# A change to a kernel

A Trainium2 kernel in raw Bass. Each change is traced through the code before it is run; then its result is given, and at the end why.

## The inputs

From the reference program:

~~~python
D_MODEL = 1024
BATCH = 1
SEQ = 256
DEPTH = 2
HEAD_DIM = 64
ROPE_THETA = 10000.0
Q_BLOCK = 128
MLA_HEADS = 4
MLA_NOPE = 64
MLA_ROPE = 32
MLA_V = 64
MLA_Q_LORA = 256
MLA_KV_LORA = 128
MOBA_HEADS = 6
MOBA_BLOCK = 256
MOBA_TOPK = 3
MOBA_Q_CHUNK = 32
DIL_HEADS = 6
DIL_PAIRS = ((128, 1), (512, 4), (2048, 16))
MLA_W = MLA_HEADS * MLA_V
MOBA_W = MOBA_HEADS * HEAD_DIM
DIL_W = DIL_HEADS * HEAD_DIM
MIX_W = MLA_W + MOBA_W + DIL_W
SPLITS = (MLA_Q_LORA, MLA_KV_LORA, MLA_ROPE, 3 * MOBA_W, 3 * DIL_W)
N_IN = sum(SPLITS)
N_EXPERTS = 64
N_GROUPS = 8
EXP_PER_GROUP = N_EXPERTS // N_GROUPS
TOP_K = 2
D_EXPERT = 256
MOE_BLOCK = 128
ALPHA = (2 * DEPTH) ** 0.25
BETA = (8 * DEPTH) ** -0.25
LN_EPS = 1e-5
RMS_EPS = 1e-6
kernel_name = "hymba_mla_moba_dilated_grouped_moe"
_drawn_inputs = setup_inputs
def setup_inputs(seed: int = 0) -> dict:
    key = jax.random.key(seed)
    ks = jax.random.split(key, 17)
    def nrm(k, shape, scale):
        return jax.random.normal(k, shape, jnp.float32) * scale
    x = nrm(ks[0], (BATCH, SEQ, D_MODEL), 1.0)
    col = jnp.concatenate([
        jnp.ones((MLA_Q_LORA + MLA_KV_LORA + MLA_ROPE + 2 * MOBA_W,), jnp.float32),
        jnp.full((MOBA_W,), BETA, jnp.float32),
        jnp.ones((2 * DIL_W,), jnp.float32),
        jnp.full((DIL_W,), BETA, jnp.float32)])
    w_in = nrm(ks[1], (DEPTH, D_MODEL, N_IN), D_MODEL ** -0.5) * col
    mla_q_norm = 1.0 + nrm(ks[2], (DEPTH, MLA_Q_LORA), 0.02)
    mla_w_uq = nrm(ks[3], (DEPTH, MLA_Q_LORA, MLA_HEADS * (MLA_NOPE + MLA_ROPE)), MLA_Q_LORA ** -0.5)
    mla_kv_norm = 1.0 + nrm(ks[4], (DEPTH, MLA_KV_LORA), 0.02)
    kv_col = jnp.tile(jnp.concatenate([jnp.ones((MLA_NOPE,), jnp.float32), jnp.full((MLA_V,), BETA, jnp.float32)]), MLA_HEADS)
    mla_w_ukv = nrm(ks[5], (DEPTH, MLA_KV_LORA, MLA_HEADS * (MLA_NOPE + MLA_V)), MLA_KV_LORA ** -0.5) * kv_col
    w_out = nrm(ks[6], (DEPTH, MIX_W, D_MODEL), MIX_W ** -0.5 * BETA)
    ln1_g = 1.0 + nrm(ks[7], (DEPTH, D_MODEL), 0.02)
    ln1_b = nrm(ks[8], (DEPTH, D_MODEL), 0.02)
    router_w = nrm(ks[9], (D_MODEL, N_EXPERTS), D_MODEL ** -0.5)
    router_b = nrm(ks[10], (N_EXPERTS,), 0.01)
    moe_w1 = nrm(ks[11], (DEPTH, N_EXPERTS, D_MODEL, D_EXPERT), D_MODEL ** -0.5)
    moe_w3 = nrm(ks[12], (DEPTH, N_EXPERTS, D_MODEL, D_EXPERT), D_MODEL ** -0.5)
    moe_w2 = nrm(ks[13], (DEPTH, N_EXPERTS, D_EXPERT, D_MODEL), D_EXPERT ** -0.5 * BETA)
    ln2_g = 1.0 + nrm(ks[14], (DEPTH, D_MODEL), 0.02)
    ln2_b = nrm(ks[15], (DEPTH, D_MODEL), 0.02)
    return {"x": x, "w_in": w_in, "mla_q_norm": mla_q_norm, "mla_w_uq": mla_w_uq,
            "mla_kv_norm": mla_kv_norm, "mla_w_ukv": mla_w_ukv, "w_out": w_out,
            "ln1_g": ln1_g, "ln1_b": ln1_b, "router_w": router_w, "router_b": router_b,
            "moe_w1": moe_w1, "moe_w3": moe_w3, "moe_w2": moe_w2,
            "ln2_g": ln2_g, "ln2_b": ln2_b}
def setup_inputs(seed=0):
    import zlib
    import numpy as np
    out = dict(_drawn_inputs(seed))
    spreads = {}
    factors = {'mla_q_norm': 8.0, 'mla_kv_norm': 8.0}
    for name, (base, spread) in spreads.items():
        noise = np.random.default_rng([zlib.crc32(name.encode()), seed]).standard_normal(out[name].shape)
        drawn = base * np.exp(spread * noise) if base else spread * noise
        out[name] = __import__('jax').numpy.asarray(drawn.astype(out[name].dtype))
    for name, factor in factors.items():
        out[name] = (out[name] * factor).astype(out[name].dtype)
    return out
~~~

## The kernel

This version passes the check below. Parts that the changes do not touch are left out, as marked.

~~~python
import numpy as np
DEPTH, SEQ, DM = 2, 256, 1024
P = 128
NT = SEQ // P
ROPE_THETA = 10000.0
MLA_HEADS, NOPE, ROPE, VDIM = 4, 64, 32, 64
Q_LORA, KV_LORA = 256, 128
HEADS, HD = 6, 64
GW = HEADS * HD
N_IN = Q_LORA + KV_LORA + ROPE + 6 * GW
QK = NOPE + ROPE
DC = DM // P
NE, NG, EPG, FE, TOP_K = 64, 8, 8, 256, 2
BLK = 32
NB = P // BLK
BATCHES = NE // NB
MAX_ROUNDS = SEQ // BLK
ALPHA = (2 * DEPTH) ** 0.25
LN_EPS, RMS_EPS = 1e-5, 1e-6
NEG = -1e30
BIG = 2.0 ** 127
SK = P + SEQ
C0 = Q_LORA + KV_LORA + ROPE
W13, W2 = 2 * DC * FE, 2 * DM
IN_COLS = [(0, C0)] + [(C0 + i * GW, GW) for i in range(6)]
# ... lines 26 to 31 stand in the diff
    r = np.arange(P)
    parts["ident"] = np.eye(P)
    parts["before"] = (r[:, None] < r[None, :])
    parts["ones"] = np.ones((P, P))
    parts["fold"] = (r[:, None] % BLK == np.arange(BLK)[None, :])
    parts["slot"] = np.broadcast_to(1 + np.arange(BLK), (P, BLK))
    for name, dim in (("64", HD), ("32", ROPE)):
        inv = np.float32(ROPE_THETA) ** (-np.arange(0, dim, 2, dtype=np.float32) / np.float32(dim))
        ang = np.arange(SEQ, dtype=np.float32)[:, None] * inv.astype(np.float32)[None, :]
        for fn, v in (("cos", np.cos(ang)), ("sin", np.sin(ang)), ("nsin", -np.sin(ang))):
            parts[fn + name] = v.reshape(NT, P, dim // 2).transpose(1, 0, 2).reshape(P, -1)
    q = np.broadcast_to(r[:, None] + P, (P, SEQ))
    k = np.broadcast_to(np.arange(SEQ), (P, SEQ))
# ... lines 45 to 48 left out
    parts["thresholds"] = np.broadcast_to(BLK * np.arange(1, MAX_ROUNDS), (P, MAX_ROUNDS - 1))
# ... lines 50 to 55 left out
def program(nc, a, consts, const_at, out):
# ... lines 57 to 66 left out
    w2 = a["moe_w2"].rearrange("l e (p c) d -> (l e) p (c d)", c=2)
# ... lines 68 to 70 left out
    with ctx:
# ... lines 72 to 80 left out
        w2_mem = sb("w2_odd", NB * W2)
# ... lines 82 to 87 left out
        w2_slots = [w2_views(w2_even), w2_views(w2_mem)]
# ... lines 89 to 142 left out
        scatter = part(NT * P)
        gate, pos = [part(NT * NE).rearrange("p (t e) -> p t e", t=NT) for i in range(2)]
        eg, hn = partial[:, 0, 0:FE], partial[:, 0, FE:2 * FE]
        hT = partial[:, 1, 0:2 * P].rearrange("p (c s) -> p c s", c=2)
        y_rows = moe_mem[:, 2 * 2 * FE:2 * 2 * FE + DM]
# ... lines 148 to 160 left out
        def const(name, lo=0, hi=None):
# ... lines 162 to 170 left out
        stats = small[:, 20:56].rearrange("p (t i s) -> p t i s", t=NT, i=3)
# ... lines 172 to 181 left out
        bank = [ctx.enter_context(nc.psum_tensor(f"bank{i}", [P, 512], F)) for i in range(8)]
# ... lines 183 to 186 left out
        Y = [[bank[4 + 2 * t + n] for n in range(2)] for t in range(NT)]
        class Signal:
            def __init__(self, name, per_layer=0, start=0):
                self.sem, self.per_layer = ctx.enter_context(nc.semaphore(name)), per_layer
                self.start = start
# ... lines 192 to 194 left out
        x_loaded = [Signal(f"x_loaded{t}") for t in range(NT)]
        stored = Signal("stored")
        half_in = Signal("block_0_first_half_in", 16)
        block_in = [Signal(f"block_{b}_in", (32 if b else 16)) for b in range(7)]
        w_out_in = [Signal(f"w_out_half{h}_in", 16) for h in range(2)]
        mla_w_in = Signal("mla_weights_in", 8 * 16)
        ln_in = [Signal(f"ln{turn + 1}_scales_in", 2 * 16) for turn in range(2)]
        w13_in = [[Signal(f"w13_{parity}_in{k}") for k in range(NB)] for parity in ("even", "odd")]
        w2_in = [[Signal(f"w2_{parity}_in{k}") for k in range(NB)] for parity in ("even", "odd")]
# ... lines 204 to 229 left out
        first_mid, first_mid_sb = Signal("first_batch_mid", 1), Signal("first_batch_mid_sb", 1)
        gathered = Signal("gathered_first_half"), Signal("gathered_second_half")
        part_psum, part_dve, part_act = Signal("part_psum", start=2 * NB), Signal("part_dve"), Signal("part_act")
        gu_psum, eg_ok, hn_ok = Signal("gu_psum"), Signal("eg_ok"), Signal("hn_ok")
        gated_ok, scT_psum, scT_sb = Signal("gated_ok"), Signal("scT_psum"), Signal("scT_sb")
        hT_psum, hT_sb = Signal("hT_psum"), Signal("hT_sb")
# ... lines 236 to 247 stand in the diff
        def plain(eng):
            eng.sem_inc(passed.sem, 1)
        def batches_before(eng, base):
            return eng.snap(base, min_val=0, max_val=DEPTH * BATCHES * MAX_ROUNDS)
        def start_batches(eng, base, l):
            after(eng, l, routed, 1)
            plain(eng)
            m = eng.value_load(iters[0:1, 0:1], min_val=BATCHES - 2, max_val=BATCHES * MAX_ROUNDS - 2)
            return m, batches_before(eng, base)
        ln_gb = ln1_gb, ln2_gb
        def load_ln(eng, l, turn):
            for j, v in enumerate("gb"):
                eng.dma_start(ln_gb[turn][:, j, :], a[f"ln{turn + 1}_{v}"][l].partition_broadcast(P)
                              ).then_inc(ln_in[turn].sem, 16)
        block = ctx.enter_context(nc.Block())
        @block.sync
        def _(sp):
# ... lines 265 to 267 left out
            for l in range(DEPTH):
# ... lines 269 to 275 left out
                def load_w13(e, k, parity):
                    for m, w in enumerate((w1, w3)):
                        sp.dma_start(w13_slots[parity][k][:, m, :, :].rearrange("p c f -> p (c f)"),
                                     w[l * NE + e * NB + k]).then_inc(w13_in[parity][k].sem, 16)
                def load_w2(e, k, parity):
                    sp.dma_start(w2_slots[parity][k].rearrange("p c d -> p (c d)"),
                                 w2[l * NE + e * NB + k]).then_inc(w2_in[parity][k].sem, 16)
                b0 = batches_before(sp, base)
                sp.wait_ge(part_psum.sem, b0 * NB + (part_psum.start - NB))
                load_block(0)
                if l == 0:
# ... lines 287 to 292 stand in the diff
                                 source.rearrange("p (h d) -> p h d", h=MLA_HEADS)[:, :, dims]).then_inc(mla_w_in.sem, 16)
                for c in range(2):
                    uq = a["mla_w_uq"][l, c * P:(c + 1) * P, :]
                    load_latent(uq_plain[:, c, :], uq, slice(0, NOPE))
                    load_latent(uq_turned[:, c, :], uq, slice(NOPE, QK))
# ... lines 298 to 320 left out
                load_ln(sp, l, 0)
# ... lines 322 to 328 left out
                load_w2(1, 2, 1)
# ... lines 330 to 332 left out
                for k in range(3):
                    load_w2(0, k, 0)
# ... lines 335 to 337 left out
                load_w2(0, 3, 0)
# ... lines 339 to 342 left out
                load_w2(1, 1, 1)
                after(sp, l, z_psum, 2)
                load_w2(1, 0, 1)
                m, b0 = start_batches(sp, base, l)
                def load_first(j, back, e, parity):
                    for k in range(NB):
                        sp.wait_ge(part_psum.sem, (b0 + j) * NB + (part_psum.start + k + 1 - back))
                        plain(sp)
                        load_w13(e, k, parity)
                def load_batch(j, back, e, parity):
                    load_first(j, back, e, parity)
                    sp.wait_ge(y2_psum.sem, (b0 + j) + (y2_psum.start + 1 - back // NB))
# ... lines 355 to 358 left out
                load_w2(1, 3, 1)
                sp.wait_ge(y2_psum.sem, b0 + (2 + y2_psum.start + 1 - 2))
                plain(sp)
                for k in range(NB):
                    load_w2(2, k, 0)
                load_batch(3, 2 * NB, 3, 1)
                for k in range(NB):
                    load_w2(3, k, 1)
                with sp.Fori(4, m, 2) as j_even:
                    for parity in range(2):
                        j = j_even + parity
                        load_batch(j, 2 * NB, j & (BATCHES - 1), parity)
                        for k in range(NB):
                            load_w2(j & (BATCHES - 1), k, parity)
                load_batch(m, 2 * NB, BATCHES - 2, 0)
# ... lines 374 to 389 stand in the diff
                cols = slice(h * 512, (h + 1) * 512)
                sp.dma_start(x_out[:, t, cols], x[:, t, cols]).then_inc(stored.sem, 16)
            sp.wait_ge(stored.sem, 4 * 16)
        @block.gpsimd
        def _(pool):
# ... lines 395 to 398 left out
            for l in range(DEPTH):
                def powers(i, lo, n):
                    after(pool, l, pow_in, i + 1)
                    nc.gpsimd.tensor_tensor(rstd[:, lo:lo + n], ms[:, lo:lo + n], const("minus_half", 0, n),
# ... lines 403 to 409 left out
                def plink(ins):
                    steps[0] += 1
                    ins.then_inc(pool_step.sem, 1)
                    after(pool, l, pool_step, steps[0])
                def by_column(v, h):
                    return r_cols[:, v, 4 * h:4 * h + 4].unsqueeze(2).broadcast_to([P, 4, NE])
                def total(first, out):
                    plink(first)
                    a0 = fold_mem[0]
                    plink(pt(a0[:, 0:2, :], a0[:, 0:2, :], a0[:, 2:4, :], ALU.add))
                    return pt(out, a0[:, 0, :], a0[:, 1, :], ALU.add)
                for h in range(2):
                    last = pt(fold_mem[h], router[:, 4 * h:4 * h + 4, :], by_column(1, h), ALU.mult)
                plink(last)
                plink(total(pt(fold_mem[0], fold_mem[0], fold_mem[1], ALU.add), fold_mem[1][:, 0, :]))
                for h in range(2):
                    last = pt(router[:, 4 * h:4 * h + 4, :], router[:, 4 * h:4 * h + 4, :], by_column(0, h), ALU.mult)
                plink(last)
                total(pt(fold_mem[0], router[:, 0:4, :], router[:, 4:8, :], ALU.add), fold_mem[0][:, 0, :]).then_inc(sums_ok.sem, 1)
# ... lines 429 to 438 left out
                for h in range(2):
                    cols = slice(h * 512, (h + 1) * 512)
                    pt(x[:, 1, cols], x[:, 1, cols], ln1_gb[:, 1, cols], ALU.add).then_inc(x1_ready.sem, 1)
# ... lines 442 to 447 left out
            pt(x[:, 0, quarter], x[:, 0, quarter], ln2_gb[:, 0, quarter], ALU.mult).then_inc(pool_step.sem, 1)
            pool.wait_ge(pool_step.sem, DEPTH * POOL_STEPS + 1)
            pt(x[:, 0, quarter], x[:, 0, quarter], ln2_gb[:, 1, quarter], ALU.add).then_inc(out_pool.sem, 1)
        @block.tensor
        def _(pe):
            for sig in (part_psum, y2_psum, y_added):
                pe.sem_inc(sig.sem, sig.start)
            base = pe.alloc_register("pe_batches")
            pe.reg_mov(base, 0)
            mm = nc.tensor.matmul
            def keep_warm(n, where=bank[3]):
                for i in range(n):
                    mm(where[:, 0:P], ident, ident, start=True, stop=True)
# ... lines 461 to 465 left out
            for l in range(DEPTH):
                def transpose_x(t):
                    for h in range(2):
# ... lines 469 to 473 left out
                        for c in range(4):
                            to = bank[2 * h + c // 2] if l and t == 0 else bank[2 * t + h]
# ... lines 476 to 770 left out
                mm(rank[:, 0:NE], const("before"), key[:, 0, :], start=True, stop=True,
                   skip_group_check=True)
# ... lines 773 to 785 left out
                def gather_first(t):
                    nc_ = nrm[t].rearrange("p (d c) -> p c d", c=DC)
                    for c in range(DC):
                        to, o = (bank[2], c * P) if c < 4 else (bank[3], (c - 4) * P) if c < 6 else (rank, (c - 4) * P)
# ... lines 790 to 798 left out
                mm(rank[:, NE:2 * NE], const("before"), key[:, 1, :], start=False, stop=True,
                   skip_group_check=True).then_inc(rank_psum.sem, 1)
                for t in range(NT):
                    last = mm(bank[0][:, 2 * NE:3 * NE], const("ones"), key[:, t, :], start=t == 0, stop=t == 1)
# ... lines 803 to 807 left out
                def gather(b):
# ... lines 809 to 811 left out
                    for c in range(DC):
                        for t in range(NT):
                            last = mm(bank[2 + c // 4][:, c % 4 * P:(c % 4 + 1) * P], xc[:, t, c, :],
# ... lines 815 to 817 left out
                def batch(j, parity, last_of_all):
                    b = b0 + (j + parity)
                    pe.wait_ge(xg_dve.sem, b + 1)
                    for k in range(NB):
                        if last_of_all and k == NB - 1:
                            keep_warm(6)
                        pe.wait_ge(w13_in[parity][k].sem, (b0 + j) * 16 + 32)
                        w = w13_slots[parity][k]
                        if k >= 2:
                            pe.wait_ge((part_dve if k % 2 == 0 else part_act).sem, b * 2 + 1)
                        for c in range(DC):
# ... lines 829 to 831 left out
                            last = mm(bank[k % 2][BLK * q:BLK * (q + 1), :], xg[:, c, BLK * k:BLK * (k + 1)],
                                      w[:, :, c, :], start=c < 4, stop=c >= 4)
                        last.then_inc(part_psum.sem, 1)
                    pe.wait_ge(part_dve.sem, b * 2 + 2)
                    pe.wait_ge(part_act.sem, b * 2 + 2)
                    for k in range(NB):
                        last = mm(bank[0][BLK * k:BLK * (k + 1), :], const("fold"), partial[:, k, :],
                                  start=True, stop=True)
                    last.then_inc(gu_psum.sem, 1)
                    pe.wait_ge(gated_ok.sem, b + 1)
                    for t in range(NT):
                        last = nc.tensor.transpose(bank[1][:, t * P:(t + 1) * P], gated[:, t, :], ident)
                    last.then_inc(scT_psum.sem, 1)
# ... lines 845 to 909 stand in the diff
                    batch(j, 1, False)
                batch(m, 0, False)
                batch(m, 1, True)
                if l < DEPTH - 1:
                    keep_warm(4)
                pe.reg_add(base, base, m + 2)
        @block.vector
        def _(v):
            base = v.alloc_register("dve_batches")
            v.reg_mov(base, 0)
            tt, ts, stt = nc.vector.tensor_tensor, nc.vector.tensor_scalar, nc.vector.scalar_tensor_tensor
# ... lines 921 to 923 left out
            def link(ins):
                steps[0] += 1
                ins.then_inc(dve_step.sem, 1)
                v.wait_ge(dve_step.sem, steps[0])
            for l in range(DEPTH):
                def signal(ins, sig, n):
                    ins.then_inc(sig.sem, 1)
                    after(v, l, sig, n)
                def copy_xT(t):
# ... lines 933 to 938 left out
                    for h, cols in ((0, (0, 1)), (1, (0, 1))) if t == 0 else ((0, (0, 1, 2, 3)),):
                        after(v, l, xT_psum, 2 * t + h + 1)
                        for c in cols:
                            last = ts(xT[:, 4 * h + c, t * P:(t + 1) * P], bank[2 * h if t == 0 else 2][:, c * P:(c + 1) * P],
                                      n2_cols[:, 0, 4 * h + c:4 * h + c + 1], n2_cols[:, 1, 4 * h + c:4 * h + c + 1],
                                      ALU.mult, ALU.add)
                        last.then_inc(xT_dve.sem, 1)
                def finish_rows(t):
                    after(v, l, xT_psum, 2 * t + 2)
                    after(v, l - 1, ln_in[1], 32)
                    for v_, op in ((0, ALU.mult), (1, ALU.add)):
# ... lines 950 to 985 left out
                def weight_sum(p, n):
                    b00, b10 = [w_blk[2 * p + 1][:, half, :] for half in (lower, upper)]
                    b01, b11 = [w_blk[2 * p + 2][:, half, :] for half in (lower, upper)]
                    if n == 1:
                        after(v, l, block_in[2 * p + 1], 32)
                        after(v, l, block_in[2 * p + 2], 32)
                        ins = tt(t_sum[p][0], b01, b00, ALU.subtract)
                    elif n == 2:
                        ins = tt(t_sum[p][1], b11, t_sum[p][0], ALU.subtract)
                    elif n == 3:
                        ins = tt(b01, b11, b01, ALU.subtract)
                    else:
                        after(v, l, prod, 7 * p + 2)
                        ins = tt(b10, b10, t_sum[p][1], ALU.subtract)
# ... lines 1000 to 1022 left out
                ts(ms[:, 2:4], sumsq[:, 2:4], 1.0 / KV_LORA, RMS_EPS, ALU.mult, ALU.add).then_inc(pow_in.sem, 1)
# ... lines 1024 to 1049 left out
                def mask(n):
                    scale = (QK if n < MLA_HEADS else HD) ** -0.5
# ... lines 1052 to 1055 left out
                    for t, (lo, hi) in enumerate(((0, P), (P, SK))):
                        last = nc.vector.tensor_tensor_reduce(
                            out=probs[n % PROBS][:, lo:hi], in0=score_bank[n if n < MLA_HEADS else n % 2][:, lo:hi],
                            in1=const(mask, P if t == 0 else 0, SEQ),
                            scale=-scale, scalar=3e38, op0=ALU.add, op1=ALU.min,
# ... lines 1061 to 1123 left out
                stt(out=router, in0=bank[7][:, 0:NE].unsqueeze(1).broadcast_to([P, DC, NE]), scalar=-1.0 / DM, in1=router,
                    op0=ALU.mult, op1=ALU.add).then_inc(router_ok.sem, 1)
                nc.vector.tensor_copy(logit_bias, bank[7][:, NE:2 * NE]).then_inc(logit_bias_ok.sem, 1)
# ... lines 1127 to 1136 left out
                def moments(t, o, eps, parts=2):
                    link(nc.vector.bn_aggr(mean_var[:, t, :], stats[:, t, 0:parts, :].rearrange("p i s -> p (i s)")))
                    ts(ms[:, o:o + 1], mean_var[:, t, 1:2], eps, None, ALU.add).then_inc(pow_in.sem, 1)
# ... lines 1140 to 1146 left out
                def stretch(turn, t, ready, halves=(0, 1)):
                    o = 4 + 2 * turn + t
                    after(v, l, pow_out, 2 + 2 * turn + t)
                    for h in halves:
                        cols = slice(h * 512, (h + 1) * 512)
                        stt(out=x[:, t, cols], in0=x[:, t, cols], scalar=rstd[:, o:o + 1], in1=ln_gb[turn][:, 1, cols],
                            op0=ALU.mult, op1=ALU.add).then_inc(ready.sem, 1)
# ... lines 1154 to 1201 left out
                def weigh(e, b):
# ... lines 1203 to 1207 left out
                    ts(here, here, -float(BLK), None, ALU.add).then_inc(gated_ok.sem, 1)
# ... lines 1209 to 1234 left out
                b0 = batches_before(v, base)
                place(1).then_inc(chosen_ok.sem, 1)
                v.wait_ge(chosen_ok.sem, b0 + 1)
                after(v, l, rank_psum, 3)
                link(nc.vector.tensor_reduce(red[:, 0:1], bank[0][:, 2 * NE:3 * NE], X, ALU.max))
                link(ts(v1[:, 0, 0:MAX_ROUNDS - 1], const("thresholds"), red[:, 0:1], None, ALU.is_lt))
                link(nc.vector.tensor_reduce(red[:, 1:2], v1[:, 0, 0:MAX_ROUNDS - 1], X, ALU.add))
                signal(ts(iters[:, :], red[:, 1:2], float(BATCHES), float(BATCHES - 2), ALU.mult, ALU.add), routed, 1)
# ... lines 1243 to 1245 left out
                v.wait_ge(gathered[0].sem, b0 + 1)
                for c in range(4):
                    last = ts(xg[:, c, :], bank[2][:, c * P:(c + 1) * P], g_cols[:, 0, c:c + 1], g_cols[:, 1, c:c + 1],
                              ALU.mult, ALU.add)
                last.then_inc(xg_dve.sem, 1)
                v.wait_ge(gathered[1].sem, b0 + 1)
                after(v, l, first_mid_sb, 1)
                for c in (6, 7):
                    last = ts(xg[:, c, :], bank[1][:, (c - 4) * P:(c - 3) * P], g_cols[:, 0, c:c + 1],
                              g_cols[:, 1, c:c + 1], ALU.mult, ALU.add)
                last.then_inc(xg_act.sem, 1)
                m, b0 = start_batches(v, base, l)
                def batch(j, last_of_all, e_next, first=False):
                    b = b0 + j
# ... lines 1260 to 1262 left out
                    if not last_of_all and not first:
                        choose_next()
                    for k in (0, 2):
                        if k == 2:
                            after(v, l, x1_ready, 2)
                        v.wait_ge(part_psum.sem, b * NB + (part_psum.start + k + 1))
                        nc.vector.tensor_copy(partial[:, k, :], bank[k % 2][:, :]).then_inc(part_dve.sem, 1)
                        if first and k == 0:
                            stretch(0, 0, x0_ready, (1,))
                            weights(1)
# ... lines 1273 to 1315 stand in the diff
                batch(0, False, 1, first=True)
                with v.Fori(1, m) as j:
                    batch(j, False, (j + 1) & (BATCHES - 1))
                batch(m, False, BATCHES - 1)
                batch(m + 1, True, None)
                v.reg_add(base, base, m + 2)
                b1 = batches_before(v, base)
                def deviation(t):
# ... lines 1324 to 1342 stand in the diff
                    center(1, 1, lambda h: Y[1][h][:, :])
                    stretch(1, 1, out_dve)
                    stretch(1, 0, out_dve, (0,))
        @block.scalar
        def _(act):
            base = act.alloc_register("act_batches")
            act.reg_mov(base, 0)
            fn = nc.scalar.activation
            act.dma_start(CT[:, 0:P], consts[:, 0:P]).then_inc(ident_in.sem, 16)
            act.wait_ge(small_set.sem, 1)
            def copy(dst, src):
                return fn(dst, src, ACT.Copy)
            copy(small[:, 8:16], small[:, 0:8])
            for l in range(DEPTH):
                def copy_xT(t, g, n):
                    after(act, l, xT_psum, n)
                    copy(xT[:, 4 * g:4 * g + 4, t * P:(t + 1) * P],
                         bank[2 * t + g][:, :].rearrange("p (c t) -> p c t", c=4)).then_inc(xT_act.sem, 1)
                def take_x(t):
                    if l == 0:
                        after(act, l, xT_psum, 2 * t + 2)
                        copy(xT[:, 4:8, t * P:(t + 1) * P], bank[2 * t + 1][:, :].rearrange("p (c t) -> p c t", c=4)
                             ).then_inc(xT_act.sem, 2 - t)
                        return
                    for h, cols in ((0, (2, 3)), (1, (2, 3))) if t == 0 else ((1, (0, 1, 2, 3)),):
                        after(act, l, xT_psum, 2 * t + h + 1)
                        for c in cols:
                            last = fn(xT[:, 4 * h + c, t * P:(t + 1) * P],
                                      bank[2 * h + 1 if t == 0 else 3][:, c * P:(c + 1) * P], ACT.Identity,
                                      scale=n2_cols[:, 0, 4 * h + c:4 * h + c + 1],
                                      bias=n2_cols[:, 1, 4 * h + c:4 * h + c + 1])
                        last.then_inc(xT_act.sem, 1)
                def normalise(l, t, halves=(0, 1)):
                    after(act, l, shift_ok, t + 1)
                    for h in halves:
                        fn(x[:, t, h * 512:(h + 1) * 512], Y[t][h][:, :], ACT.Identity,
                           scale=rstd[:, 6 + t:7 + t], bias=shift[:, t:t + 1]).then_inc(n2_ready.sem, 1)
                def take_roped(i, dst, t):
                    after(act, l, ropT_psum, i + 1)
                    copy(dst[:, :, t * P:(t + 1) * P],
                         turn_bank[i][:, 0:GW].rearrange("p (i t) -> p i t", i=3)).then_inc(ropT_sb.sem, 1)
                def copy_bank(p, n):
# ... lines 1385 to 1387 left out
                    copy(w_blk[2 * p + 1][:, n - 1, :], q_bank[p][:, 0:GW]).then_inc(copied.sem, 1)
# ... lines 1389 to 1395 left out
                def take_turned(i):
                    for z in range(2):
# ... lines 1398 to 1400 left out
                        copy(probsT[z], pT_bank[z][:, 0:SK]).then_inc(pT_sb.sem, 1)
                def take_output(i):
                    after(act, l, o_psum, i + 1)
                    copy(oT[:, i, :], o_bank[:, 0:SEQ]).then_inc(o_sb.sem, 1)
# ... lines 1405 to 1408 left out
                for t in range(NT):
                    after(act, l, h_psum, t + 1)
                    copy(c0[:, t, :], bank[t][:, 0:C0]).then_inc(h_act.sem, 1)
# ... lines 1412 to 1417 left out
                fn(ckvT, bank[5][:, 0:SEQ], ACT.Identity, scale=g_kv).then_inc(cT_sb.sem, 1)
# ... lines 1419 to 1421 left out
                copy(qaT[:, 0:2, :], bank[6][:, :].rearrange("p (i t) -> p i t", i=2)).then_inc(up_act.sem, 1)
                after(act, l, up_psum, 2)
                copy(qan[:, :, PLAIN:], bank[7][:, 0:2 * P].rearrange("p (t n) -> p t n", t=NT)).then_inc(up_act.sem, 1)
                take_roped(1, kT[0], 1)
                after(act, l, up_psum, 3)
                copy(kaT[:, 0:2, :], bank[6][:, :].rearrange("p (i t) -> p i t", i=2)).then_inc(up_act.sem, 1)
# ... lines 1428 to 1431 left out
                for i, dst in enumerate((qaT, kaT)):
# ... lines 1433 to 1436 left out
                    copy(dst[:, 2, :], bank[6 + i][:, 0:SEQ]).then_inc(upT_sb.sem, 1)
# ... lines 1438 to 1463 left out
                def route(t):
                    after(act, l, z_lin, t + 1)
                    fn(ez[:, t, :], ez[:, t, :], ACT.Exp, scale=-1.0).then_inc(z_exp.sem, 1)
                    fn(nrm[t], x[:, t, :], ACT.Identity, scale=rstd[:, 4 + t:5 + t], bias=shift[:, t:t + 1]
                       ).then_inc(n_ready.sem, 1)
                def seed(t, halves=(0, 1)):
                    for h in halves:
                        after(act, l, y_set, 2 * t + h + 1)
                        after(act, l, (x0_ready, x1_ready)[t], h + 1)
                        copy(Y[t][h][:, :], x[:, t, h * 512:(h + 1) * 512]).then_inc(y_seeded.sem, 1)
# ... lines 1474 to 1477 left out
                for q in (2, 3):
                    after(act, l, xT_psum, 6 + q)
                    copy(xT[:, 2 * q:2 * q + 2, P:2 * P],
                         (bank[3], bank[7])[q - 2][:, 0:256].rearrange("p (c t) -> p c t", c=2)).then_inc(xT_act.sem, 1)
                route(1)
                m, b0 = start_batches(act, base, l)
                seed(0, (0,))
                def copy_gathered(g):
                    act.wait_ge(gathered[1].sem, g + 1)
                    copy(xg[:, 4:8, :], bank[3][:, :].rearrange("p (c s) -> p c s", c=4)).then_inc(xg_act.sem, 1)
                after(act, l, cols_in, 96)
                after(act, l, first_mid, 1)
                for c in range(2):
                    last = fn(xg[:, 4 + c, :], bank[3][:, c * P:(c + 1) * P], ACT.Identity,
                              scale=g_cols[:, 0, 4 + c:5 + c], bias=g_cols[:, 1, 4 + c:5 + c])
                last.then_inc(first_mid_sb.sem, 1)
                def batch(j, last_of_all, first=False):
                    b = b0 + j
                    for k in (1, 3):
                        act.wait_ge(part_psum.sem, b * NB + (part_psum.start + k + 1))
                        copy(partial[:, k, :], bank[k % 2][:, :]).then_inc(part_act.sem, 1)
                        if first and k == 1:
                            seed(0, (1,))
# ... lines 1501 to 1516 stand in the diff
                batch(m, False)
                batch(m + 1, True)
                act.reg_add(base, base, m + 2)
                normalise(l, 0, (0, 1) if l < DEPTH - 1 else (1,))
def kernel(**inputs):
# ... lines 1522 to 1530 left out
    shape = (1, SEQ, DM)
# ... lines 1532 to 1535 left out
~~~

## The check

Each version is built for the chip and then run in the instruction-level simulator with its race detector on. The run must end, and the outputs must be finite and agree with the reference within bounds. A version can fail by a data race, a semaphore race, a deadlock, NaN or inf, wrong values, a read of memory that it has not written, or a refusal by the build. The simulator fills memory that was never written with NaN and refuses most reads of bytes that still belong to an earlier tile. The race detector takes semaphore waits and drains, with what follows from them, as order. Queue order serves between TensorE's matmuls and transposes, except in the row-tile case below; on another engine it does not order a compute instruction's write after an earlier compute instruction's read, whatever the distance. It also counts as data races, when nothing orders them, two engines on one PSUM bank and 32-partition quadrant, reads included; two matmuls from different row tiles of one tiling mode into one bank and quadrant; and two Pool instructions in which different Q7 cores both read or both write the same 16 partitions, the cores being counted from each operand's start partition. A wait on an engine's compute instruction covers its earlier compute instructions. Most reads of SBUF or PSUM bytes last written under another tensor's name are refused, padding included.

## Change 1, to the kernel above

~~~diff
--- before.py
+++ after.py
@@ -26,6 +26,7 @@
 PAIRS = (MLA_HEADS + 2 * HEADS) // 2
 PROBS = 6
 POOL_STEPS = 8
+LAST_COLS = ((0, 512), (512, 768), (768, 1024))
 DIL_PAIRS = ((128, 1), (512, 4), (2048, 16))
 def shape_constants():
     parts = {}
@@ -236,12 +237,11 @@
         y2_psum, y2_dve, y2_act, y_added = (
             Signal("y2_psum", start=2), Signal("y2_dve"), Signal("y2_act"), Signal("y_added", start=NT))
         pool_step = Signal("pool_step", POOL_STEPS)
-        w2_first_in = Signal("w2_last_first_half_in", 2 * 16)
+        w2_last_in = [[Signal(f"w2_last_part{i}_row{c}_in", 16) for c in range(2)] for i in range(3)]
         shift_ok, n2_ready = Signal("n2_shift_ok", 2), Signal("n2_ready", 4)
         out_dve, out_pool = Signal("out_dve"), Signal("out_pool")
-        half_step, hn_half = Signal("dve_half_step", 6), Signal("hn_last_first_half", 1)
-        hT_half, hT_half_sb = Signal("hT_last_first_half_psum", 1), Signal("hT_last_first_half_sb", 1)
-        y2_first, y_half = Signal("y2_last_first_half_psum", 1), Signal("y_first_half_added", 2)
+        y2_part, y_third_sb = Signal("y2_last_parts_psum", 2), Signal("y_last_third_part_sb", 1)
+        y_part = Signal("y_last_first_half_added", 2)
         dve_step, dve_batch_step = Signal("dve_step"), Signal("dve_batch_step")
         def after(eng, l, sig, n):
             eng.wait_ge(sig.sem, l * sig.per_layer + (n + sig.start))
@@ -287,6 +287,9 @@
                     sp.dma_start(x[:, 1, :], x_in[:, 1, :]).then_inc(x_loaded[1].sem, 16)
                 load_block(1)
                 load_block(2)
+                if l:
+                    sp.wait_ge(part_psum.sem, b0 * NB + (part_psum.start - 1))
+                    load_ln(sp, l - 1, 1)
                 sp.wait_ge(y2_psum.sem, b0 + y2_psum.start)
                 def load_latent(to, source, dims):
                     sp.dma_start(to.rearrange("p (h d) -> p h d", h=MLA_HEADS),
@@ -374,16 +377,15 @@
                 for k in range(NB):
                     load_w2(BATCHES - 2, k, 0)
                 load_batch(m, NB, BATCHES - 1, 1)
-                for k in range(2):
-                    load_w2(BATCHES - 1, k, 1)
-                for h in range(2):
-                    for k in range(2, NB):
-                        e = l * NE + ((BATCHES - 1) * NB + k)
-                        sp.dma_start(w2_slots[1][k][:, :, h * 512:(h + 1) * 512],
-                                     w2[e].rearrange("p (c d) -> p c d", c=2)[:, :, h * 512:(h + 1) * 512]
-                                     ).then_inc((w2_in[1][k] if h else w2_first_in).sem, 16)
-                sp.wait_ge(part_psum.sem, (b0 + m) * NB + (part_psum.start + 2 * NB - 1))
-                load_ln(sp, l, 1)
+                last = l * NE + (BATCHES - 1) * NB
+                for sigs, (lo, hi) in zip(w2_last_in, LAST_COLS):
+                    for c in range(2):
+                        sp.dma_start(w2_mem[:, :].rearrange("p (k c d) -> p c k d", k=NB, c=2)[:, c, :, lo:hi],
+                                     w2[last:last + NB].rearrange("e p (c d) -> p c e d", c=2)[:, c, :, lo:hi]
+                                     ).then_inc(sigs[c].sem, 16)
+                if l == DEPTH - 1:
+                    sp.wait_ge(part_psum.sem, (b0 + m) * NB + (part_psum.start + 2 * NB - 1))
+                    load_ln(sp, l, 1)
                 sp.reg_add(base, base, m + 2)
             for t, h, sig, n in ((1, 0, out_dve, 1), (1, 1, out_dve, 2), (0, 1, out_pool, 1), (0, 0, out_dve, 3)):
                 sp.wait_ge(sig.sem, n)
@@ -845,65 +847,63 @@
                     if not last_of_all:
                         gather(b + 1)
                     else:
-                        keep_warm(12)
+                        keep_warm(8)
                     pe.wait_ge(scT_sb.sem, b + 1)
                     hc = hn.rearrange("p (f c) -> p c f", c=2)
                     def turn_hidden(c):
                         return nc.tensor.transpose(bank[1][:, SEQ + c * P:SEQ + (c + 1) * P], hc[:, c, :], ident)
-                    if last_of_all:
-                        after(pe, l, hn_half, 1)
-                        turn_hidden(0).then_inc(hT_half.sem, 1)
-                    else:
-                        pe.wait_ge(hn_ok.sem, b + 1)
-                        turn_hidden(0)
-                        turn_hidden(1).then_inc(hT_psum.sem, 1)
-                        pe.wait_ge(hT_sb.sem, b + 1)
+                    pe.wait_ge(hn_ok.sem, b + 1)
+                    turn_hidden(0)
+                    turn_hidden(1).then_inc(hT_psum.sem, 1)
+                    pe.wait_ge(hT_sb.sem, b + 1)
                     if not last_of_all:
                         pe.wait_ge(xg_dve.sem, b + 2)
                         pe.wait_ge(xg_act.sem, b + 2)
-                    def down(h, c):
+                    def down(c, lo, hi, to):
                         for k in range(NB):
-                            last = mm(bank[2 + h][BLK * k:BLK * (k + 1), :], hT[:, c, BLK * k:BLK * (k + 1)],
-                                      w2_slots[parity][k][:, c, h * 512:(h + 1) * 512], start=c == 0, stop=c == 1)
+                            last = mm(to[BLK * k:BLK * (k + 1), 0:hi - lo],
+                                      hT[:, c, BLK * k:BLK * (k + 1)], w2_slots[parity][k][:, c, lo:hi],
+                                      start=c == 0, stop=c == 1)
                         return last
-                    def add_rows(t, h):
-                        return mm(Y[t][h][:, :], scatter[:, t * P:(t + 1) * P], y_rows[:, h * 512:(h + 1) * 512],
+                    def add_rows(t, lo, hi):
+                        h = lo // 512
+                        return mm(Y[t][h][:, lo - 512 * h:hi - 512 * h], scatter[:, t * P:(t + 1) * P], y_rows[:, lo:hi],
                                   start=False, stop=True, skip_group_check=True)
                     if last_of_all:
-                        for k in range(2):
-                            pe.wait_ge(w2_in[parity][k].sem, (b0 + j) * 8 + 16)
-                        after(pe, l, w2_first_in, 2 * 16)
-                        after(pe, l, hT_half_sb, 1)
-                        down(0, 0)
-                        pe.wait_ge(hn_ok.sem, b + 1)
-                        turn_hidden(1).then_inc(hT_psum.sem, 1)
-                        pe.wait_ge(hT_sb.sem, b + 1)
-                        down(0, 1).then_inc(y2_first.sem, 1)
-                        for k in range(NB):
-                            pe.wait_ge(w2_in[parity][k].sem, (b0 + j) * 8 + 16)
-                            for c in range(2):
-                                last = mm(bank[3][BLK * k:BLK * (k + 1), :], hT[:, c, BLK * k:BLK * (k + 1)],
-                                          w2_slots[parity][k][:, c, 512:1024], start=c == 0, stop=c == 1)
-                        last.then_inc(y2_psum.sem, 1)
+                        first, third, fourth = LAST_COLS
+                        after(pe, l, w2_last_in[0][0], 16)
+                        down(0, *first, bank[2])
+                        after(pe, l, w2_last_in[0][1], 16)
+                        down(1, *first, bank[2]).then_inc(y2_part.sem, 1)
+                        after(pe, l, w2_last_in[1][0], 16)
+                        down(0, *third, bank[3])
+                        after(pe, l, w2_last_in[1][1], 16)
+                        down(1, *third, bank[3]).then_inc(y2_part.sem, 1)
+                        pe.wait_ge(y2_dve.sem, b + 1)
+                        for t in range(NT):
+                            add_rows(t, *first).then_inc(y_part.sem, 1)
+                        after(pe, l, w2_last_in[2][0], 16)
+                        down(0, *fourth, bank[0])
+                        after(pe, l, w2_last_in[2][1], 16)
+                        down(1, *fourth, bank[0]).then_inc(y2_psum.sem, 1)
+                        after(pe, l, y_third_sb, 1)
+                        for t in range(NT):
+                            add_rows(t, *third)
+                        pe.wait_ge(y2_act.sem, b + 1)
+                        for t in range(NT):
+                            add_rows(t, *fourth).then_inc(y_added.sem, 1)
                     else:
                         for k in range(NB):
-                            pe.wait_ge(w2_in[parity][k].sem, (b0 + j) * 8 + 16)
-                        down(0, 0)
-                        down(0, 1)
-                        down(1, 0)
-                        down(1, 1).then_inc(y2_psum.sem, 1)
-                    pe.wait_ge(y2_dve.sem, b + 1)
-                    if last_of_all:
-                        add_rows(0, 0).then_inc(y_half.sem, 1)
-                        pe.wait_ge(y2_act.sem, b + 1)
-                        add_rows(0, 1).then_inc(y_added.sem, 1)
-                        add_rows(1, 0).then_inc(y_half.sem, 1)
-                        add_rows(1, 1).then_inc(y_added.sem, 1)
-                    else:
+                            pe.wait_ge(w2_in[parity][k].sem, (b0 + j) * 8 + (16 - 16 * l * parity))
+                        for h in range(2):
+                            down(0, 512 * h, 512 * h + 512, bank[2 + h])
+                            last = down(1, 512 * h, 512 * h + 512, bank[2 + h])
+                        last.then_inc(y2_psum.sem, 1)
+                        pe.wait_ge(y2_dve.sem, b + 1)
                         pe.wait_ge(y2_act.sem, b + 1)
                         for t in range(NT):
-                            add_rows(t, 0)
-                            add_rows(t, 1).then_inc(y_added.sem, 1)
+                            add_rows(t, 0, 512)
+                            add_rows(t, 512, 1024).then_inc(y_added.sem, 1)
                 m, b0 = start_batches(pe, base, l)
                 with pe.Fori(0, m, 2) as j:
                     batch(j, 0, False)
@@ -1273,43 +1273,20 @@
                             weigh(0, b)
                             choose_next()
                     v.wait_ge(eg_ok.sem, b + 1)
-                    own = [0]
-                    def blink(ins):
-                        own[0] += 1
-                        ins.then_inc(dve_batch_step.sem, 1)
-                        v.wait_ge(dve_batch_step.sem, b * 3 + own[0])
-                    def by_half(ap, c):
-                        return ap.rearrange("p (f c) -> p c f", c=2)[:, c, :]
-                    def activate(e, gate_in, up, out, step):
-                        step(ts(e, e, 1.0, None, ALU.add))
-                        step(nc.vector.reciprocal(e, e))
-                        step(tt(e, e, gate_in, ALU.mult))
-                        return tt(out, e, up, ALU.mult)
                     gate_in, up = bank[0][:, 0:FE], bank[0][:, FE:2 * FE]
-                    if last_of_all:
-                        def hlink(ins):
-                            own[0] += 1
-                            ins.then_inc(half_step.sem, 1)
-                            after(v, l, half_step, own[0])
-                        for c, sig in ((0, hn_half), (1, hn_ok)):
-                            activate(by_half(eg, c), by_half(gate_in, c), by_half(up, c), by_half(hn, c), hlink
-                                     ).then_inc(sig.sem, 1)
-                        v.sem_inc(dve_batch_step.sem, 3)
-                    else:
-                        activate(eg, gate_in, up, hn, blink).then_inc(hn_ok.sem, 1)
+                    stt(out=eg, in0=eg, scalar=1.0, in1=gate_in, op0=ALU.add, op1=ALU.mult).then_inc(dve_batch_step.sem, 1)
+                    v.wait_ge(dve_batch_step.sem, b + 1)
+                    stt(out=hn, in0=eg, scalar=0.5, in1=up, op0=ALU.mult, op1=ALU.mult).then_inc(hn_ok.sem, 1)
                     if not last_of_all:
                         copy_gathered(b + 1)
                     v.wait_ge(hT_psum.sem, b + 1)
                     turned_h = bank[1][:, SEQ:2 * SEQ].rearrange("p (c s) -> p c s", c=2)
-                    if last_of_all:
-                        nc.vector.tensor_copy(hT[:, 1, :], turned_h[:, 1, :]).then_inc(hT_sb.sem, 1)
-                    else:
-                        nc.vector.tensor_copy(hT, turned_h).then_inc(hT_sb.sem, 1)
+                    nc.vector.tensor_copy(hT, turned_h).then_inc(hT_sb.sem, 1)
                     if not last_of_all:
                         v.wait_ge(scT_psum.sem, b + 1)
                         weigh(e_next, b + 1)
                     if last_of_all:
-                        after(v, l, y2_first, 1)
+                        after(v, l, y2_part, 1)
                     else:
                         v.wait_ge(y2_psum.sem, b + (y2_psum.start + 1))
                     nc.vector.tensor_copy(y_rows[:, 0:512], bank[2][:, :]).then_inc(y2_dve.sem, 1)
@@ -1324,19 +1301,18 @@
                     after(v, l, pow_out, 4 + t)
                     ts(shift[:, t:t + 1], mean_var[:, t, 0:1], rstd[:, 6 + t:7 + t], -1.0, ALU.mult, ALU.mult
                        ).then_inc(shift_ok.sem, 1)
-                after(v, l, y_half, 1)
-                nc.vector.bn_stats(stats[:, 0, 0, :], Y[0][0][:, :])
+                for t in range(NT):
+                    after(v, l, y_part, t + 1)
+                    nc.vector.bn_stats(stats[:, t, 0, :], Y[t][0][:, :])
                 v.wait_ge(y_added.sem, b1 * NT + 1)
                 link(nc.vector.bn_stats(stats[:, 0, 1, :], Y[0][1][:, :]))
                 moments(0, 6, LN_EPS / ALPHA ** 2)
+                v.wait_ge(y_added.sem, b1 * NT + 2)
+                link(nc.vector.bn_stats(stats[:, 1, 1, :], Y[1][1][:, :]))
+                deviation(0)
+                moments(1, 7, LN_EPS / ALPHA ** 2)
                 if l == DEPTH - 1:
                     center(1, 0, lambda h: Y[0][h][:, :], (0,))
-                after(v, l, y_half, 2)
-                nc.vector.bn_stats(stats[:, 1, 0, :], Y[1][0][:, :])
-                deviation(0)
-                v.wait_ge(y_added.sem, b1 * NT + 2)
-                link(nc.vector.bn_stats(stats[:, 1, 1, :], Y[1][1][:, :]))
-                moments(1, 7, LN_EPS / ALPHA ** 2)
                 if l < DEPTH - 1:
                     deviation(1)
                 else:
@@ -1501,16 +1477,20 @@
                             seed(1)
                             after(act, l, y_seeded, 4)
                     act.wait_ge(gu_psum.sem, b + 1)
-                    fn(eg, bank[0][:, 0:FE], ACT.Exp, scale=-1.0).then_inc(eg_ok.sem, 1)
+                    fn(eg, bank[0][:, 0:FE], ACT.Tanh, scale=0.5).then_inc(eg_ok.sem, 1)
                     act.wait_ge(scT_psum.sem, b + 1)
                     copy(scatter, bank[1][:, 0:SEQ]).then_inc(scT_sb.sem, 1)
                     if not last_of_all:
                         copy_gathered(b + 1)
+                    if last_of_all:
+                        (lo, hi), (end, _) = LAST_COLS[1:]
+                        after(act, l, y2_part, 2)
+                        copy(y_rows[:, lo:hi], bank[3][:, 0:hi - lo]).then_inc(y_third_sb.sem, 1)
+                    act.wait_ge(y2_psum.sem, b + (y2_psum.start + 1))
+                    if last_of_all:
+                        copy(y_rows[:, end:], bank[0][:, 0:DM - end]).then_inc(y2_act.sem, 1)
                     else:
-                        after(act, l, hT_half, 1)
-                        copy(hT[:, 0, :], bank[1][:, SEQ:SEQ + P]).then_inc(hT_half_sb.sem, 1)
-                    act.wait_ge(y2_psum.sem, b + (y2_psum.start + 1))
-                    copy(y_rows[:, 512:1024], bank[3][:, :]).then_inc(y2_act.sem, 1)
+                        copy(y_rows[:, 512:1024], bank[3][:, :]).then_inc(y2_act.sem, 1)
                 batch(0, False, first=True)
                 with act.Fori(1, m) as j:
                     batch(j, False)
~~~

### Trace

1. The hunks in order.
- H1: adds `LAST_COLS`, widths 512, 256, 256.
- H2: six `w2_last_in` signals (16 per layer), `y2_part` (2), `y_third_sb` (1), `y_part` (2); the half signals go.
- H3: SP loads layer `l - 1`'s ln2 scales after `load_block(2)` of layer `l`.
- H4: SP loads the last batch's w2 as six DMAs into `w2_mem`, off `w2_in[1][k]`; ln2 loads at the end only for the last layer.
- H5: PE last batch in three column parts into `bank[2]`, `bank[3]`, `bank[0]`; new `w2_in` wait value.
- H6: DVE activation becomes two `stt`; `dve_batch_step` once per batch.
- H7: DVE final statistics reordered, waiting on `y_part` and `y_added`.
- H8: ACT uses Tanh, and copies the last batch from `bank[3]` and `bank[0]`.

2. H3: does the later ln2 load meet its readers? With `b0 = m + 2`, the wait is `(m+2)*4 + 7`, equal to the old `(0+m)*4 + 8 + 8 - 1 = 4m + 15`. `finish_rows` waits `after(v, l - 1, ln_in[1], 32)`, value 32. The printed layer-0 tail reads only `Y`, `mean_var` and `rstd`. ACT's `take_x` reads `n2_cols`, whose loader is left out. `load_block(1)` and `load_block(2)` now come first; the body of `load_block` is left out too. Layer 1's load brings `ln_in[1]` to 64 as before.

3. H4 and H5: the counts on `w2_in[1][k]`. Take m = 14. Odd loads in layer 0 cover batches 1, 3, ..., 13: seven loads, 112. PE waits `j*8 + 16` with j = 0..12, giving 16..112. In layer 1, b0 = 16 and the wait is `(16+j)*8 + 16 - 16 = 128 + 8j`; the first odd load gives 128 and the seventh 224 at j = 12. For parity 0 the correction is 0: eight loads give 128, and layer 1 starts at 144. The counts agree.

4. H4: shapes and overwrite order. Each DMA is `[128, 4, hi-lo]` on both sides, with expert k, row c. `w2_views` is left out; `load_w2` rearranges a slot as `"p c d -> p (c d)"`, which fits `(k c d)`. `load_batch(m, NB, ...)` waits `y2_psum >= b0 + m + 2 + 1 - 1`, i.e. batch m-1 done, the last reader of the odd slot. Each signal has one DMA per layer, waited at `16*l + 16`. PE waits all six before using the matching part.

5. H6 and H8: the arithmetic. ACT gives tanh(g/2); `(eg + 1) * g * 0.5 * up` equals sigmoid(g)·g·up. Each `stt` has one PSUM input and an immediate scalar. The Trainium skill, "ScalarE: Activation LUTs", puts tanh in the exp set. `dve_batch_step` now rises once per batch, the last included, so `b + 1` is exact. Other uses of it in left-out lines cannot be seen.

6. H5: `bank[1]` in the last batch. PE waits `scT_sb >= b + 1` (ACT's read of columns 0:256 done) and `hn_ok` before `turn_hidden`. DVE reads after `hT_psum`, and PE waits `hT_sb`. That is the order of an ordinary batch.

7. H5: `bank[0]` as the fourth target. Its last readers before that write are ACT's Tanh and DVE's two `stt`. DVE waits `eg_ok` first, and PE waited `hn_ok >= b + 1`, so all three reads precede `down(0, *fourth, bank[0])`. ACT reads it after `y2_psum >= b + 3`. PE's next layer writes `bank[0]` only after `pe.wait_ge(y2_act.sem, b + 1)`. `bank[3]`: `keep_warm(8)` precedes `down` on the TensorE queue; ACT reads after `y2_part` 2; PE waits `y_third_sb` before the trailing `keep_warm(4)`. `bank[2]` is read after `y2_part` 1 and covered by `y2_dve`. In `down`, each quadrant gets `start` at c = 0 and adds at c = 1, with no other start between.

8. H8: `(lo, hi), (end, _) = LAST_COLS[1:]` gives 512, 768, 768. The copies fill `y_rows[:, 512:768]` and `[:, 768:1024]`. Is the write ordered after batch m's `add_rows` reads? `y2_part` rides on a later matmul, and a wait covers the engine's earlier instructions. `y2_act` still rises once per batch.

9. H5: `add_rows` for third and fourth write `Y[t][1]` columns 0:256 and 256:512 without `start`, adding where earlier batches set the bits. `y_part` 1, 2 mark `Y[0][0]`, `Y[1][0]`; PE then writes only banks 0, 5 and 7, so DVE's reads of banks 4 and 6 meet no writer.

10. H7: the value of `y_added`. It starts at 2 and gains 2 per batch, so after B batches it holds 2 + 2B. With `b1 = B`, `b1*2 + 1` is met by the next-to-last batch's first increment? Count: after batch B-2 (B-1 batches done) the value is 2B. The last batch gives 2B + 1 (t = 0) and 2B + 2 (t = 1). So the waits are exact: `+1` covers `Y[0][1]`, `+2` covers `Y[1][1]`. At `+1` DVE reads bank 5 while PE writes bank 7, a different bank.

11. H7: DVE neighbours. The first-half `bn_stats` are followed by linked second-half ones, so `bn_aggr` sees both parts; `stats` parts are disjoint. `deviation(0)` waits `pow_out` 4, which follows `moments(0)`'s `pow_in`; `moments(0)` still precedes `moments(1)`, so the `pow_in` order holds. `mean_var[:, 1]` is disjoint from `mean_var[:, 0]`.

12. H7 against ACT's `normalise(l, 0, ...)`, released by `shift_ok` from `deviation(0)`. In layer 0 ACT reads banks 4 and 5. DVE's reads of both precede `deviation(0)` and the wait covers them; DVE then touches no PSUM in `moments(1)` or `deviation(1)`. In layer 1 ACT reads only half 1, `Y[0][1]`, bank 5. DVE's `center(1, 0, ..., (0,))` now follows `deviation(0)` and reads `Y[0][0]`, bank 4, then `center(1, 1, ...)` banks 6 and 7. Banks differ; writes go to `x[:, 0, 0:512]` against ACT's `x[:, 0, 512:1024]`. The body of `center` is left out. The link in `moments(1)` precedes it, and the later `stretch(1, 0, out_dve, (0,))` follows further DVE work whose links are in that unseen body.

13. Removed waits. `hn_half`, `hT_half`, `hT_half_sb`, `half_step` lose both sides. The last batch's `w2_in` waits are replaced by `w2_last_in`. The net semaphore count changes by six plus three less seven, plus two. No cycle: PE's `y2_dve` wait needs only `y2_part` 1; ACT's `y2_part` 2 comes before PE's `y_third_sb` wait.

14. Weighing. No fault follows from the printed lines. The riskiest new access is PE's write of the fourth part into `bank[0]`, closed by `pe.wait_ge(hn_ok.sem, b + 1)`; next is the moved `center(1, 0, ...)`, kept on bank 4 while ACT holds bank 5. The remaining doubt is Tanh accuracy and the unseen bodies. The forecast is a pass.

Verdict before the run: it passes the check (chance of passing: 77 in 100).

### Result

The version passed the check. It also gave the right result on a Trainium2 chip.

## Why change 1 passed

A near version failed with a data race:

~~~text
PsumBankConflict: PSUM bank conflict (core 0): PE WRITE(bank3) and the earlier Activation READ(bank3) both use PSUM bank 3, partitions 0-31, and nothing orders them: the earlier instruction is Activation instruction #198 and engine PE is only synchronized with Activation instructions through #197.
Prior Instruction I-4906 : ACT Activation wait:S[y2_last_parts_psum]>=2 out=[dt.float32@moe_set+1536:[[4096, 128], [1, 256]]] in=[dt.float32@bank3_set:[[512, 128], [1, 256]], 0, 1, 0] func=ActivationFunctionType.Copy  update:S[y_last_third_part_sb]++1
[cut]
~~~

From that version to this one (the hunks that bear on the fault; 3 others are left out):

~~~diff
--- before.py
+++ after.py
@@ -860,10 +860,9 @@
                         pe.wait_ge(xg_dve.sem, b + 2)
                         pe.wait_ge(xg_act.sem, b + 2)
-                    def down(c, lo, hi):
-                        h = lo // 512
+                    def down(c, lo, hi, to):
                         for k in range(NB):
-                            last = mm(bank[2 + h][BLK * k:BLK * (k + 1), lo - 512 * h:hi - 512 * h],
+                            last = mm(to[BLK * k:BLK * (k + 1), 0:hi - lo],
                                       hT[:, c, BLK * k:BLK * (k + 1)], w2_slots[parity][k][:, c, lo:hi],
-                                      start=c == 0, stop=c == 1, skip_group_check=last_of_all)
+                                      start=c == 0, stop=c == 1)
                         return last
                     def add_rows(t, lo, hi):
@@ -874,21 +873,21 @@
                         first, third, fourth = LAST_COLS
                         after(pe, l, w2_last_in[0][0], 16)
-                        down(0, *first)
+                        down(0, *first, bank[2])
                         after(pe, l, w2_last_in[0][1], 16)
-                        down(1, *first).then_inc(y2_part.sem, 1)
+                        down(1, *first, bank[2]).then_inc(y2_part.sem, 1)
                         after(pe, l, w2_last_in[1][0], 16)
-                        down(0, *third)
+                        down(0, *third, bank[3])
                         after(pe, l, w2_last_in[1][1], 16)
-                        down(1, *third).then_inc(y2_part.sem, 1)
+                        down(1, *third, bank[3]).then_inc(y2_part.sem, 1)
                         pe.wait_ge(y2_dve.sem, b + 1)
                         for t in range(NT):
                             add_rows(t, *first).then_inc(y_part.sem, 1)
                         after(pe, l, w2_last_in[2][0], 16)
-                        down(0, *fourth)
+                        down(0, *fourth, bank[0])
                         after(pe, l, w2_last_in[2][1], 16)
-                        down(1, *fourth).then_inc(y2_psum.sem, 1)
+                        down(1, *fourth, bank[0]).then_inc(y2_psum.sem, 1)
                         after(pe, l, y_third_sb, 1)
                         for t in range(NT):
-                            add_rows(t, *third).then_inc(y_part.sem, 1)
+                            add_rows(t, *third)
                         pe.wait_ge(y2_act.sem, b + 1)
                         for t in range(NT):
@@ -1489,12 +1483,13 @@
                     if not last_of_all:
                         copy_gathered(b + 1)
-                    lo = 512
                     if last_of_all:
-                        lo, hi = LAST_COLS[1]
+                        (lo, hi), (end, _) = LAST_COLS[1:]
                         after(act, l, y2_part, 2)
-                        copy(y_rows[:, lo:hi], bank[3][:, lo - 512:hi - 512]).then_inc(y_third_sb.sem, 1)
-                        lo = hi
+                        copy(y_rows[:, lo:hi], bank[3][:, 0:hi - lo]).then_inc(y_third_sb.sem, 1)
                     act.wait_ge(y2_psum.sem, b + (y2_psum.start + 1))
-                    copy(y_rows[:, lo:], bank[3][:, lo - 512:]).then_inc(y2_act.sem, 1)
+                    if last_of_all:
+                        copy(y_rows[:, end:], bank[0][:, 0:DM - end]).then_inc(y2_act.sem, 1)
+                    else:
+                        copy(y_rows[:, 512:1024], bank[3][:, :]).then_inc(y2_act.sem, 1)
                 batch(0, False, first=True)
                 with act.Fori(1, m) as j:
~~~

Splitting the last down projection into three column parts lets PE write the fourth part while ACT copies out the third, so these two parts need different PSUM banks. The rule comes from the Trainium skill, "PSUM — Partial Sum Buffer": two engines on one bank and quadrant collide even at disjoint columns.

In the near version `down` wrote to `bank[2 + h]` with `h = lo // 512`, so columns 512:768 and 768:1024 both landed in `bank[3]`. ACT's copy of the third part, I-4906, starts once `y2_last_parts_psum` reaches 2. PE waits `after(pe, l, y_third_sb, 1)` only after `down(1, *fourth)`. Between `y2_part` 2 and that wait PE waits only on DVE and DMA, so nothing orders the write after ACT's read. The message names bank 3 and that copy. The PE instruction is cut from the message. In the printed code the only PE writes to `bank[3]` between `y2_part` 2 and the `y_third_sb` wait are those of the fourth part, and the first of them, in `down(0, *fourth)`, is on partitions 0-31.

This version sends the fourth part to `bank[0]`, and ACT copies it with `copy(y_rows[:, end:], bank[0][:, 0:DM - end])`. The earlier readers of `bank[0]` are covered by `pe.wait_ge(hn_ok.sem, b + 1)`: it follows DVE's two `stt`, and DVE waited `eg_ok` for ACT's Tanh. In layer 0 `bank[3]` is next written by `keep_warm(4)`, after the `y_third_sb` wait; in the last layer that call is skipped.

The trace in hindsight. Step 7 decided it: the fourth part goes to `bank[0]` behind `hn_ok`, and PE rewrites `bank[3]` only after `y_third_sb`. It did not say outright that `bank[0]` keeps PE off the bank ACT is reading. Two lists are too short, without harm to the forecast. Step 2 says the layer-0 tail reads only `Y`, `mean_var` and `rstd`, but `moments` also reads `stats` and `normalise` reads `shift`; neither is the ln2 buffer. Step 9 says PE then writes only banks 0, 5 and 7, but in layer 0 `keep_warm(4)` also writes bank 3, which is neither bank 4 nor bank 6. Steps 2, 4, 5 and 12 rested on left-out lines (the `n2_cols` loader, `load_block`, `w2_views`, other uses of `dve_batch_step`, `center`), and step 11 took `pow_out` to follow `pow_in` in unprinted Pool code. The pass settles these for the check, and the right result on the chip settles the doubt about Tanh accuracy for these inputs.

To carry over. When a matmul output is split into column parts so that evacuation overlaps the next part, check that the part PE writes lies in a different PSUM bank or quadrant from the part being read, since disjoint columns do not help. Check also that the borrowed bank's earlier readers are covered by a wait PE has already passed.
